# Two transformer stacks with mixed attention branches, norms and feed-forward layers

A Trainium2 kernel in Tile, and a series of changes to it. Each change is traced through the code, then its result is given.

The kernel runs a 256 by 1024 activation, kept in SBUF as two 128-row tiles `self.x`, through two layers of one block, a norm, and two layers of a second block, and stores it by DMA. Weights stream into "wr" tiles over the sync queue, and `split` divides most of them into a high and a low float32r part, so that TensorE builds each product with a split weight from three matmuls into PSUM. PSUM holds two tags of four slots, "acc" and "at"; ScalarE and VectorE evacuate them into SBUF tiles such as the 2 KiB "g2" tiles. The adaptive shifts and gates are computed by closures in `self.todo`, which `fill` pops between other work. Tile derives the semaphores from the recorded accesses, and a new tile of a tag whose slots are all held waits until an earlier tile's last access has freed one.

## The inputs

The reference program's inputs, by name, type and shape:

~~~text
x: float32 [1, 256, 1024]
c: float32 [1, 1024]
positions: int32 [1, 256]
w_ada: float32 [2, 1024, 6144]
b_ada: float32 [2, 6144]
norm1_g: float32 [2, 1024]
norm2_g: float32 [2, 1024]
w_in: float32 [2, 1024, 7200]
q_norm_g: float32 [2, 768]
w_uq: float32 [2, 768, 768]
kv_norm_g: float32 [2, 256]
w_ukv: float32 [2, 256, 1024]
w_o_mla: float32 [2, 512, 1024]
w_o_sb: float32 [2, 512, 1024]
w_o_moba: float32 [2, 512, 1024]
w_out: float32 [2, 1024, 1024]
w_ff1: float32 [2, 1024, 4096]
w_ff2: float32 [2, 4096, 1024]
final_norm_g: float32 [1024]
positions_2: int32 [1, 256]
attn_pre_norm_2: float32 [2, 1024]
attn_post_norm_2: float32 [2, 1024]
ffn_pre_norm_2: float32 [2, 1024]
ffn_post_norm_2: float32 [2, 1024]
w_in_2: float32 [2, 1024, 2844]
b_forget_2: float32 [2, 4]
b_nsa_gate_2: float32 [2, 24]
cmp_pos_k_2: float32 [2, 32, 64]
cmp_w1_k_2: float32 [2, 2048, 256]
cmp_w2_k_2: float32 [2, 256, 64]
cmp_pos_v_2: float32 [2, 32, 64]
cmp_w1_v_2: float32 [2, 2048, 256]
cmp_w2_v_2: float32 [2, 256, 64]
w_out_2: float32 [2, 1024, 1024]
w_up_2: float32 [2, 1024, 5632]
conv_w_2: float32 [2, 3, 5632]
conv_b_2: float32 [2, 5632]
w_down_2: float32 [2, 2816, 1024]
~~~

## The kernel

This version passes the check below. Parts that the changes do not touch are left out, as marked.

~~~python
import math
import numpy as np
import concourse.bass as bass
import concourse.tile as tile
from concourse import mybir
F32 = mybir.dt.float32
I32 = mybir.dt.int32
R = mybir.dt.float32r
AF = mybir.ActivationFunctionType
OP = mybir.AluOpType
AX = mybir.AxisListType.X
P = 128
S = 256
D = 1024
EPS = 1e-6
BIG = 1e30
THETA = 500000.0
FFC = 22
def shape_consts():
    p = np.arange(P)[:, None]
    f = np.arange(P)[None, :]
    out = {}
# ... lines 23 to 25 left out
    def count(q, k):
        d = q - k
        ok = d >= 0
        return (ok & (d <= 128)).astype(int) + (ok & (d % 4 == 0) & (d <= 512)) + (ok & (d % 16 == 0) & (d <= 2048))
    def dil(q, k):
        n = count(q, k)
        return np.where(n > 0, -np.log(np.maximum(n, 1)), BIG)
# ... lines 33 to 45 left out
    inv16 = THETA ** (-np.arange(0, 16, 2) / 16.0)
    first, second = np.concatenate([inv32, inv16] * 2), np.concatenate([inv16] * 2)
    out["inv"] = np.repeat(np.concatenate([first, second])[None, :], P, 0)
    off = np.concatenate([[0.0] * 24, [0.5] * 24] * 2 + [[0.0] * 8, [0.5] * 8] * 2)
    out["half"] = np.repeat(off[None, :], P, 0)
    return {k: np.ascontiguousarray(v, np.float32) for k, v in out.items()}
CONST_AT = {}
_at = 0
for _k, _v in shape_consts().items():
    CONST_AT[_k] = (_at, _v.shape[1])
    _at += _v.shape[1]
CONST_W = _at
def const_array():
    return np.ascontiguousarray(np.concatenate(list(shape_consts().values()), 1), np.float32)
class Net:
    def __init__(self, tc, ctx, T, out):
        self.tc, self.nc, self.T, self.out = tc, tc.nc, T, out
        pool = lambda **k: ctx.enter_context(tc.tile_pool(**k))
        self.cp = pool(name="cp", bufs=1)
        self.wp = pool(name="wp", bufs=3)
        self.sp = pool(name="sp", bufs=2)
        self.bp = None
        self.phase = "init"
        self.nw = 4
        self.mods, self.todo = {}, []
        self.pp = pool(name="pp", bufs=4, space=bass.MemoryType.PSUM)
        self.n = 0
    def nm(self, s):
        self.n += 1
        return f"{s}.{self.phase}_{self.n}"
    def t(self, tag, shape, dt=F32, bufs=2):
        return self.sp.tile(list(shape), dt, name=self.nm(tag), tag=tag, bufs=bufs)
    def b(self, tag, shape, dt=F32, bufs=1):
        return self.bp.tile(list(shape), dt, name=self.nm(tag), tag=tag, bufs=bufs)
    def g2(self, shape=(P, 512), dt=F32):
        return self.sp.tile(list(shape), dt, name=self.nm("g2"), tag="g2", bufs=6)
    def at(self):
        return self.pp.tile([P, 512], F32, name=self.nm("at"), tag="at", bufs=4)
    def acc(self):
        return self.pp.tile([P, 512], F32, name=self.nm("acc"), tag="acc", bufs=4)
    def act(self, out, in_, func=AF.Copy, **k):
        return self.nc.scalar.activation(out, in_, func, **k)
    def tt(self, out, a, b, op):
        return self.nc.vector.tensor_tensor(out, a, b, op=op)
    def ts(self, out, a, s1, op0, s2=None, op1=None):
        if op1 is None:
            return self.nc.vector.tensor_scalar(out, a, s1, None, op0=op0)
        return self.nc.vector.tensor_scalar(out, a, s1, s2, op0=op0, op1=op1)
    def stt(self, out, a, s, b, op0, op1):
        return self.nc.vector.scalar_tensor_tensor(out, a, s, b, op0=op0, op1=op1)
    def mm(self, out, l, r, start, stop):
        self.nc.tensor.matmul(out, l, r, start=start, stop=stop)
    def split(self, H, L, src):
        self.act(H, src)
        self.tt(L, src, H.bitcast(F32), OP.subtract)
    def wload(self, parts, kc, n):
        raw = self.wp.tile([P, kc, n], F32, name=self.nm("wr"), tag="wr", bufs=3)
        for sl, ap in parts:
            self.nc.sync.dma_start(raw[sl], ap)
        return raw
    def granule(self, raw):
        shape = [P] + list(raw.shape[1:])
        H = self.wp.tile(shape, R, name=self.nm("wh"), tag="wh", bufs=self.nw)
        L = self.wp.tile(shape, R, name=self.nm("wl"), tag="wl", bufs=self.nw)
        self.split(H, L, raw)
        return H, L
    def wsplit(self, raw, kc, n):
        out = []
        step = max(1, 1024 // n)
        for a in range(0, kc, step):
            m = min(step, kc - a)
            H, L = self.granule(raw[:, a:a + m, :])
            out += [(H[:, i, :], L[:, i, :]) for i in range(m)]
        return out
    def piece(self, W, k0, kc, c0, n):
        src = W[k0 * P:(k0 + kc) * P, c0:c0 + n].rearrange("(k p) c -> p k c", p=P)
        return self.wload([(slice(0, P), src)], kc, n)
    def weights(self, W, k0, kc, c0, n):
        return self.wsplit(self.piece(W, k0, kc, c0, n), kc, n)
    def mm3_rows(self, out, x, xk, w, wk, n, t, first, last, c0=0):
        xs = slice(t * P, (t + 1) * P)
        (xh, xl), (wh, wl) = x, w[wk]
        self.mm(out, xh[:, xk, xs], wh[:, c0:c0 + n], first, False)
        self.mm(out, xh[:, xk, xs], wl[:, c0:c0 + n], False, False)
        self.mm(out, xl[:, xk, xs], wh[:, c0:c0 + n], False, last)
    def mm3_cols(self, out, x, xk, w, wk, first, last):
        (xh, xl), (wh, wl) = x, w
        self.mm(out, wh[:, wk, :], xh[:, xk, :], first, False)
        self.mm(out, wh[:, wk, :], xl[:, xk, :], False, False)
        self.mm(out, wl[:, wk, :], xh[:, xk, :], False, last)
    def rows_product(self, x, x0, K, W, c0, n, evac):
        step = 4 if n > 256 else 8
        ps = [self.acc() for _ in range(2)]
        for k0 in range(0, K, step):
            kc = min(step, K - k0)
            w = self.weights(W, k0, kc, c0, n)
            for t in range(2):
                for k in range(kc):
                    self.mm3_rows(ps[t][:, :n], x, x0 + k0 + k, w, k, n, t, k0 + k == 0, k0 + k == K - 1)
        for t in range(2):
            evac(t, ps[t][:, :n])
    def cols_product(self, x, K, W, c0, psum=None):
        raw = self.piece(W, 0, K, c0, 256)
        ps = (psum or self.acc)()
        for m in range(2):
            w = self.granule(raw[:, :, m * P:(m + 1) * P])
            for k in range(K):
                self.mm3_cols(ps[:, m * S:(m + 1) * S], x, k, w, k, k == 0, k == K - 1)
        return ps
    def out_product(self, acc, x, xk, w, first, last):
        for k in range(len(w)):
            for t in range(2):
                for h in range(2):
                    self.mm3_rows(acc[t][h], x, xk + k, w, k, 512, t, first and k == 0, last and k == len(w) - 1, h * 512)
    def new_acc(self):
        return [[self.acc() for _ in range(2)] for _ in range(2)]
    def setup(self):
        nc, cp = self.nc, self.cp
        nc.scalar.preload_act_table_set("natural_log_exp_and_others")
        cst = cp.tile([P, CONST_W], F32, name="cst", tag="cst")
        nc.scalar.dma_start(cst, self.T["consts"])
        self.c = {k: cst[:, a:a + w] for k, (a, w) in CONST_AT.items()}
        self.ident = self.c["ident"]
        self.eps = cp.tile([P, 1], F32, name="eps", tag="eps")
        nc.vector.memset(self.eps, EPS)
        self.one = cp.tile([P, 1], F32, name="one", tag="one")
        nc.vector.memset(self.one, 1.0)
        self.x = []
        for t in range(2):
            xt = cp.tile([P, D], F32, name=f"x{t}", tag=f"x{t}")
            nc.scalar.dma_start(xt, self.T["x"][0, t * P:(t + 1) * P, :])
            self.x.append(xt)
    def columns(self):
        T, nc = self.T, self.nc
        self.col = {}
        for tag, names in (("col0", ("norm1_g", "norm2_g", "b_ada")),
# ... lines 182 to 184 left out
            for n in names:
                m = T[n].shape[0] * T[n].shape[1] // P
                nc.gpsimd.dma_start(st[at:at + m, :], T[n].rearrange("l (k p) -> (l k) p", p=P))
                spans.append((n, at, m))
                at += m
            ps = self.at()
            nc.tensor.transpose(ps[:, 0:at], st[0:at, :], self.ident[0:at, 0:at])
            col = self.cp.tile([P, at], F32, name=tag, tag=tag)
# ... lines 193 to 195 left out
    def rope_tables(self):
        nc, cp = self.nc, self.cp
        N = 128
# ... lines 199 to 216 left out
        def rnd(x):
            self.ts(x, x, magic, OP.add)
            self.ts(x, x, -magic, OP.add)
# ... lines 220 to 238 left out
        for name, at, step, s0, c0, half in (("rt0", 0, 48, 0, 24, 16), ("rt1", 0, 48, 16, 40, 8), ("rt2", 96, 16, 0, 8, 8)):
            CS = cp.tile([P, 2, half], F32, name=name + "c", tag=name + "c")
            SN = cp.tile([P, 2, 2, half], F32, name=name + "s", tag=name + "s")
            v = q[:, at:at + 2 * step].rearrange("p (t n) -> p t n", t=2)
            nc.vector.tensor_copy(CS, v[:, :, c0:c0 + half])
            nc.vector.tensor_copy(SN[:, :, 1, :], v[:, :, s0:s0 + half])
            self.ts(SN[:, :, 0, :], v[:, :, s0:s0 + half], -1.0, OP.mult)
            tabs.append((CS, SN, half))
        self.rope_mla, self.rope_mb, self.rope_2 = tabs
    def rope(self, x1, x2, g, tab, t):
        CS, SN, half = tab
        cos = CS[:, t, None, :].to_broadcast([P, g, half])
        nsn = SN[:, t, None, 0, :].to_broadcast([P, g, half])
        sn = SN[:, t, None, 1, :].to_broadcast([P, g, half])
        a = self.t("ropea", [P, g, half], F32, 1)
        b = self.t("ropeb", [P, g, half], F32, 1)
        self.tt(a, x2, nsn, OP.mult)
        self.tt(b, x1, sn, OP.mult)
        self.tt(x1, x1, cos, OP.mult)
        self.tt(x2, x2, cos, OP.mult)
        self.tt(x1, x1, a, OP.add)
        self.tt(x2, x2, b, OP.add)
    def bcast(self, src, n, tag="mod", bufs=2):
        b = (self.b if tag == "bcs" else self.t)(tag, [P, n], F32, bufs)
        self.nc.gpsimd.dma_start(b, src[None, :].to_broadcast([P, n]))
        return b
    def rstd(self, parts, width, junk):
        ss = self.t("ss", [P, 8], F32, 4)
        for i, (a, j) in enumerate(zip(parts, junk)):
            self.act(j, a, AF.Square, accum_out=ss[:, i:i + 1])
        if len(parts) == 2:
            self.tt(ss[:, 0:1], ss[:, 0:1], ss[:, 1:2], OP.add)
        self.act(ss[:, 2:3], ss[:, 0:1], AF.Ln, scale=1.0 / width, bias=self.eps)
# ... lines 272 to 277 left out
        return ss[:, 6:7]
    def to_hT(self, H, L, src, t, gain, shift=None):
        n = src.shape[1] // P
        for a in range(0, n, 4):
            b = min(n, a + 4)
            ps = self.at()
            h = self.g2((P, 4, P))
            for i in range(a, b):
                self.nc.tensor.transpose(ps[:, (i - a) * P:(i - a + 1) * P], src[:, i * P:(i + 1) * P], self.ident)
            for i in range(a, b):
                o, p = h[:, i - a, :], ps[:, (i - a) * P:(i - a + 1) * P]
                g = gain[:, i:i + 1]
                if i % 2:
                    if shift is None:
                        self.act(o, p, AF.Copy, scale=g)
                    else:
                        self.act(o, p, AF.Identity, scale=g, bias=shift[:, i:i + 1])
                elif shift is None:
                    self.ts(o, p, g, OP.mult)
                else:
                    self.ts(o, p, g, OP.mult, shift[:, i:i + 1], OP.add)
            sl = (slice(None), slice(a, b), slice(t * P, (t + 1) * P))
            self.split(H[sl], L[sl], h[:, 0:b - a, :])
    def norm_hT(self, gain, shift=None):
        H = self.t("hTh", [P, 8, S], R, 1)
        L = self.t("hTl", [P, 8, S], R, 1)
        for t in range(2):
            xn = self.t("xn", [P, D], F32, 2)
            r = self.rstd([self.x[t]], D, [xn])
            self.ts(xn, self.x[t], r, OP.mult)
            self.to_hT(H, L, xn, t, gain, shift)
        return H, L
    def softmax_heads(self, qT, kT, mask, rscale=None, guard=False):
        ps = self.at()
        self.mm(ps[:, 0:P], qT[:, 0:P], kT[:, 0:P], True, True)
# ... lines 313 to 333 left out
        return pT
    def av(self, out, v, pT, first, last):
        self.mm(out, v(0), pT[:, 0:S], first, False)
        self.mm(out[:, P:S], v(1), pT[:, S:3 * P], False, last)
    def attend(self, heads, oT, chunk):
        H, L = oT
        ps = self.at()
        for j, branches in enumerate(heads):
            o = ps[64 * j:64 * j + 64, 0:S]
            for i, (qT, kT, mask, v, rs, guard) in enumerate(branches):
                pT = self.softmax_heads(qT, kT, mask, rs, guard)
                self.av(o, v, pT, i == 0, i == len(branches) - 1)
        self.split(H[:, chunk, :], L[:, chunk, :], ps[:, 0:S])
    def new_oT(self, n=4):
        return self.b("oTh", [P, n, S], R, 2), self.b("oTl", [P, n, S], R, 2)
    def transpose_rows(self, dst, src, t, scale=None):
        n = len(dst)
        for a in range(0, n, 4):
            b = min(n, a + 4)
            ps = self.acc()
            for i in range(a, b):
                self.nc.tensor.transpose(ps[:, (i - a) * P:(i - a + 1) * P], src[:, i * P:(i + 1) * P], self.ident)
            for i in range(a, b):
                self.act(dst[i][:, t * P:(t + 1) * P], ps[:, (i - a) * P:(i - a + 1) * P], scale=1.0 if scale is None else scale)
    def c_act(self):
        nc = self.nc
# ... lines 360 to 368 left out
        crep = self.cp.tile([P, 8, 32], F32, name="crep", tag="crep")
        nc.vector.memset(crep, 0.0)
        nc.vector.tensor_copy(crep[:, :, 0], ps[:, 0:8])
        self.crep = crep
    def want(self, l, j, rows=False, gain=None):
        T, cell = self.T, {}
        def half(h, psum):
            if not cell:
                cell["o"] = self.bcast(T["b_ada"][l, j * D:(j + 1) * D], D) if rows else self.t("modc", [P, 8], F32, 8)
                self.mods[l, j] = cell["o"]
            out = cell["o"]
            c0 = j * D + h * 512
            ps = psum()
            for k0 in (0, 4):
                raw = self.piece(T["w_ada"][l], k0, 4, c0, 512)
                for g in range(4):
                    self.mm(ps[32 * g:32 * g + 32, :], self.crep[:, k0 + g, :], raw[:, g, :], k0 == 0, k0 == 4)
            part = self.g2()
            self.act(part, ps)
            o = psum()
            if rows:
                self.mm(o, self.c["quad"], part, True, True)
                sl = slice(h * 512, (h + 1) * 512)
                self.tt(out[:, sl], out[:, sl], o, OP.add)
                return
            for i in range(4):
                self.mm(o[:, i:i + 1], part[:, i * P:(i + 1) * P], self.c["quad"][:, 0:1], True, True)
            at, sl = 8 * j + 4 * h, slice(4 * h, 4 * h + 4)
            self.tt(out[:, sl], o[:, 0:4], self.col["b_ada"][l][:, at:at + 4], OP.add)
            if gain is not None:
                self.stt(out[:, sl], out[:, sl], 1.0, self.col[gain][l][:, sl], OP.add, OP.mult)
        self.todo += [lambda p: half(0, p), lambda p: half(1, p)]
    def residual_gate(self, t, acc, gate):
        for h in range(2):
            sl = slice(h * 512, (h + 1) * 512)
            tmp = self.g2()
            self.tt(tmp, acc[h], gate[:, sl], OP.mult)
            self.tt(self.x[t][:, sl], self.x[t][:, sl], tmp, OP.add)
    def stick_head(self, qT, kT, v, out):
        c = self.c
        ps = self.at()
        self.mm(ps[:, 0:S], kT[:, 0:P], qT, True, True)
        self.mm(ps[:, S:3 * P], kT[:, P:S], qT[:, P:S], True, True)
        zm = self.t("s", [P, 3 * P], F32, 3)
        self.tt(zm, ps[:, :3 * P], c["zmask"], OP.add)
        e = self.t("fm", [P, 3 * P], F32, 2)
        self.act(e, zm, AF.Abs)
        self.act(e, e, AF.Exp, scale=-1.0)
        self.act(e, e, AF.Ln, bias=self.one)
        self.stt(e, zm, 0.0, e, OP.max, OP.add)
        rp = self.at()
        self.mm(rp[:, 0:S], c["tri"], e[:, 0:S], True, False)
        self.mm(rp[:, P:S], c["upper"][:, P:S], e[:, S:3 * P], False, True)
        self.mm(rp[:, S:3 * P], c["tri"], e[:, S:3 * P], True, True)
        self.tt(zm, zm, rp[:, :3 * P], OP.subtract)
        aT = self.t("pT", [P, 3 * P], F32, 2)
        self.act(aT, zm, AF.Exp)
        self.av(out, v, aT, True, True)
    def branch_merge(self, l, hT, gc, oT, W, merged, first, psum, on_pair=None):
        for i in range(4):
            z = self.cols_product(hT, 8, self.T["w_in"][l], gc + i * 256, psum)
            e = self.g2()
            self.sigmoid(e, z)
            o = self.cols_product(oT, 4, W, i * 256, psum)
            dst = merged[:, 2 * i:2 * i + 2, :].rearrange("p a b -> p (a b)")
            if first:
                self.tt(dst, o, e, OP.mult)
            else:
                self.tt(e, o, e, OP.mult)
                self.tt(dst, dst, e, OP.add)
            if on_pair is not None:
                on_pair(i, dst)
    def sigmoid(self, e, z):
        self.act(e, z, AF.Exp, scale=-1.0)
        self.ts(e, e, 1e18, OP.min)
        self.act(e, e, AF.Ln, bias=self.one[0:e.shape[0]])
        self.act(e, e, AF.Exp, scale=-1.0)
    def fill(self, n=1, psum=None):
        for _ in range(n):
            if self.todo:
                ph, self.phase = self.phase, "ada"
                self.todo.pop(0)(psum or self.acc)
                self.phase = ph
    def block1_layer(self, l, bp):
        nc, T = self.nc, self.T
        self.bp = bp
        W = T["w_in"][l]
        B1, A1 = self.mods[l, 0], self.mods[l, 1]
        self.phase = "n1"
        hT = self.norm_hT(A1, B1)
        vt = lambda: self.b("v", [P, 2, 512], F32, 3)
        self.want(l, 2, True)
        self.want(l, 3)
        self.want(l, 4, gain="norm2_g")
# ... lines 463 to 467 left out
        for i in range(3):
            self.rows_product(hT, 0, 8, W, i * 352, 352,
                              lambda t, ps, i=i: self.act(lat[t][:, i * 352:(i + 1) * 352], ps))
        lh = self.b("qkT", [P, 8, S], R, 4)
        ll = self.b("qkT", [P, 8, S], R, 4)
# ... lines 473 to 498 left out
            def evac(t, ps, part=part):
                row = self.g2()
                self.act(row[:, 0:384], ps)
                rv = row[:, 0:384].rearrange("p (g d) -> p g d", d=96)
                self.rope(rv[:, :, 64:80], rv[:, :, 80:96], 4, self.rope_mla, t)
                pt = self.acc()
                for i in range(4):
                    nc.tensor.transpose(pt[0:96, i * P:(i + 1) * P], rv[:, i, :], self.ident)
                self.act(qT[0:96, 4 * part:4 * part + 4, t * P:(t + 1) * P],
                         pt[0:96, :].rearrange("p (k c) -> p k c", c=P), scale=-1.0 / math.sqrt(96.0))
            self.rows_product(latT, 0, 6, T["w_uq"][l], 384 * part, 384, evac)
        for part in range(2):
            def evac(t, ps, part=part):
                row = self.g2()
                pv = ps.rearrange("p (g d) -> p g d", d=P)
                rv = row[:, 0:384].rearrange("p (g d) -> p g d", d=96)
                self.act(rv[:, :, 0:64], pv[:, :, 0:64])
                nc.vector.tensor_copy(rv[:, :, 64:96], lat[t][:, None, 1024:1056].to_broadcast([P, 4, 32]))
                self.act(v_la[:, t, 256 * part:256 * part + 256].rearrange("p (g d) -> p g d", d=64), pv[:, :, 64:128])
                pt = self.acc()
                for i in range(4):
                    nc.tensor.transpose(pt[0:96, i * P:(i + 1) * P], rv[:, i, :], self.ident)
                self.act(kT[0:96, 4 * part:4 * part + 4, t * P:(t + 1) * P],
                         pt[0:96, :].rearrange("p (k c) -> p k c", c=P))
# ... lines 523 to 532 left out
        v_mb = vt()
        self.rows_product(hT, 0, 8, W, 3616, 512, lambda t, ps: self.act(v_mb[:, t, :], ps))
        self.fill()
        qkm = self.b("qkT", [P, 8, S], F32, 4)
        for part in range(2):
            def evac(t, ps, part=part):
                row = self.g2()
                self.act(row, ps)
                rv = row.rearrange("p (g d) -> p g d", d=64)
                self.rope(rv[:, :, 0:8], rv[:, :, 8:16], 8, self.rope_mb, t)
                self.transpose_rows([qkm[:, 4 * part + i, :] for i in range(4)], row, t, -0.125 if part == 0 else None)
            self.rows_product(hT, 0, 8, W, 2592 + 512 * part, 512, evac)
            self.fill()
        cm = self.c["cmask"]
        self.phase = "laa"
        o_la = self.new_oT()
        for i in range(4):
            self.attend([[(qT[0:96, 2 * i + j, :], kT[0:96, 2 * i + j, :], cm,
                           lambda t, h=2 * i + j: v_la[:, t, h * 64:h * 64 + 64], None, False)] for j in range(2)], o_la, i)
        self.phase = "mg1"
        merged = self.b("merged", [P, 8, S], F32, 1)
        self.branch_merge(l, hT, 5152, o_sb, T["w_o_sb"][l], merged, True, self.acc)
        self.fill(2)
        self.phase = "mba"
        o_mb = self.new_oT()
        for i in range(4):
            self.attend([[(qkm[64 * j:64 * j + 64, i, :], qkm[64 * j:64 * j + 64, 4 + i, :], cm,
                           lambda t, h=2 * i + j: v_mb[:, t, h * 64:h * 64 + 64], None, False)] for j in range(2)], o_mb, i)
        self.phase = "mg2"
        self.branch_merge(l, hT, 4128, o_la, T["w_o_mla"][l], merged, False, self.acc)
        self.fill(20)
        self.phase = "wout"
        gate1 = self.mods[l, 2]
        acc = self.new_acc()
        def out_pair(i, dst):
            mh = self.g2((P, 2, S), R)
            ml = self.g2((P, 2, S), R)
            self.split(mh.rearrange("p a b -> p (a b)"), ml.rearrange("p a b -> p (a b)"), dst)
            self.out_product(acc, (mh, ml), 0, self.weights(T["w_out"][l], 2 * i, 2, 0, D), i == 0, i == 3)
        self.branch_merge(l, hT, 6176, o_mb, T["w_o_moba"][l], merged, False, self.at, out_pair)
        for t in range(2):
            self.residual_gate(t, acc[t], gate1)
    def block1_ffn(self, l):
        T = self.T
        self.want(l, 5, True)
        self.phase = "n2"
        hT = self.norm_hT(self.mods[l, 4], self.mods[l, 3])
        self.phase = "ff"
        acc = self.new_acc()
        for i in range(16):
            z = self.cols_product(hT, 8, T["w_ff1"][l], i * 256, self.at)
            u = self.g2()
            self.act(u, z, AF.Relu)
            self.tt(u, u, u, OP.mult)
            fh = self.g2((P, 2, S), R)
            fl = self.g2((P, 2, S), R)
            self.split(fh.rearrange("p a b -> p (a b)"), fl.rearrange("p a b -> p (a b)"), u)
            self.out_product(acc, (fh, fl), 0, self.weights(T["w_ff2"][l], 2 * i, 2, 0, D), i == 0, i == 15)
            if i in (4, 8):
                self.fill(1, self.at)
        for t in range(2):
            self.residual_gate(t, acc[t], self.mods[l, 5])
    def final_norm(self):
        g = self.bcast(self.T["final_norm_g"], D)
        for t in range(2):
            junk = self.t("xn", [P, D], F32, 2)
            r = self.rstd([self.x[t]], D, [junk])
            self.stt(self.x[t], self.x[t], r, g, OP.mult, OP.mult)
    def post_norm(self, acc, g):
        for t in range(2):
            junk = self.t("xn", [P, D], F32, 2)
            r = self.rstd(acc[t], D, [junk[:, 0:512], junk[:, 512:1024]])
            for h in range(2):
                sl = slice(h * 512, (h + 1) * 512)
                tmp = self.g2()
                self.stt(tmp, acc[t][h], r, g[:, sl], OP.mult, OP.mult)
                self.tt(self.x[t][:, sl], self.x[t][:, sl], tmp, OP.add)
    def compress(self, l, kv, row, pos, w1, win_out):
# ... lines 611 to 628 left out
        for g in range(2):
            src = k2[:, g, 0:240].rearrange("p (n j) -> p j n", j=16)
            for j0, src in ((0, k2[:, g, 0:240]), (8, k2[:, g, 16:256])):
                sv = src.rearrange("p (n j a) -> p j n a", j=8, a=2)[:, :, :, 0]
# ... lines 633 to 684 left out
    def block2_layer(self, l):
        nc, T = self.nc, self.T
        W = T["w_in_2"][l]
# ... lines 688 to 697 left out
        def evac_q(t, ps):
            row = self.g2()
            self.act(row.rearrange("p (i g d) -> p g i d", i=4, g=2), ps.rearrange("p (g i d) -> p g i d", g=2, i=4))
            rv = row.rearrange("p (g d) -> p g d", d=64)
            self.rope(rv[:, :, 0:8], rv[:, :, 8:16], 8, tab, t)
            self.transpose_rows([nq[:, i, :] for i in range(4)], row, t, -0.125)
# ... lines 704 to 718 left out
        def evac_w(t, ps):
            row = self.g2()
            self.act(row[:, 0:280], ps)
            rv = row[:, 0:128].rearrange("p (g d) -> p g d", d=64)
            self.rope(rv[:, :, 0:8], rv[:, :, 8:16], 2, tab, t)
            self.transpose_rows([nq[:, 5, :]], row[:, 0:128], t)
            nc.vector.tensor_copy(v_n[:, t, 128:256], row[:, 128:256])
            gt = gates[:, t, :]
            self.tt(gt, row[:, 256:280], bg, OP.add)
            self.act(gt, gt, AF.Exp, scale=-1.0)
            self.ts(gt, gt, 1.0, OP.add)
            nc.vector.reciprocal(gt, gt)
# ... lines 731 to 770 left out
        for i in range(4):
            ps = self.at()
            for j in range(2):
                o = ps[64 * j:64 * j + 64, 0:S]
                r = slice(64 * j, 64 * j + 64)
                h = 4 * j + i
                self.mm(o, vb[:, 2 * i + j, :], pcT, True, False)
                for b in range(2):
                    gs = gates.rearrange("p t (h b) -> p t h b", b=3)[:, :, h, 1 + b]
                    pT = self.softmax_heads(nq[r, i, :], nq[r, 4 + b, :], c["cmask"], gs, True)
                    self.av(o, lambda t: v_n[:, t, 128 * b + 64 * j:128 * b + 64 * j + 64], pT, False, b == 1)
            self.split(mix[0][:, 2 + i, :], mix[1][:, 2 + i, :], ps[:, 0:S])
        self.phase = "fxp"
        fqk = self.b("qkT", [P, 8, S], F32, self.nqk)
        for i in range(2):
            ps = self.cols_product(hT, 8, W, i * 256)
            self.act(fqk[:, 2 * i:2 * i + 2, :].rearrange("p a b -> p (a b)"), ps, scale=-0.125 if i == 0 else 1.0)
        bf = self.bcast(T["b_forget_2"][l], 4, "bcs", 2)
        lf = self.b("lf", [P, 2, 4], F32, 1)
        def evac_f(t, ps):
            self.act(v_n[:, t, 256:512], ps[:, 0:256])
            self.tt(lf[:, t, :], ps[:, 256:260], bf, OP.add)
        self.rows_product(hT, 0, 8, W, 512, 260, evac_f)
        lf2 = lf.rearrange("p t h -> p (t h)")
        la = self.b("lfa", [P, 8], F32, 1)
        self.act(la, lf2, AF.Abs)
        self.act(la, la, AF.Exp, scale=-1.0)
        self.act(la, la, AF.Ln, bias=self.one)
        self.stt(lf2, lf2, 0.0, la, OP.min, OP.subtract)
        def fox_mask(h):
            cp = self.at()
            self.mm(cp[:, 0:S], lf[:, 0, h:h + 1].to_broadcast([P, P]), c["upper"], True, False)
            self.mm(cp[:, P:S], lf[:, 1, h:h + 1].to_broadcast([P, P]), c["upper"][:, 0:P], False, True)
            m = self.t("fm", [P, 3 * P], F32, 2)
            self.tt(m[:, 0:P], cp[:, 0:P], c["cmask"][:, 0:P], OP.add)
            self.tt(m[:, P:3 * P], cp[:, 0:S], c["cmask"][:, P:3 * P], OP.add)
            return m
        self.phase = "fxa"
        for i in range(2):
            heads = []
            for j in range(2):
                h, r = 2 * i + j, slice(64 * j, 64 * j + 64)
                heads.append([(fqk[r, i, :], fqk[r, 2 + i, :], fox_mask(h),
                               lambda t, h=h: v_n[:, t, 256 + h * 64:320 + h * 64], None, True)])
            self.attend(heads, mix, i)
        self.phase = "dip"
        def evac_d(t, ps):
            row = self.g2()
            self.act(row, ps)
            rv = row.rearrange("p (g d) -> p g d", d=64)
            self.rope(rv[:, :, 0:8], rv[:, :, 8:16], 8, tab, t)
            self.transpose_rows([fqk[:, 4 + i, :] for i in range(2)], row[:, 0:256], t, -0.125)
            self.transpose_rows([fqk[:, 6 + i, :] for i in range(2)], row[:, 256:512], t)
        self.rows_product(hT, 0, 8, W, 2076, 512, evac_d)
        self.rows_product(hT, 0, 8, W, 2588, 256, lambda t, ps: self.act(v_d[:, t, 0:256], ps))
        self.phase = "dia"
        for i in range(2):
            self.attend([[(fqk[64 * j:64 * j + 64, 4 + i, :], fqk[64 * j:64 * j + 64, 6 + i, :], c["dmask"],
                           lambda t, h=2 * i + j: v_d[:, t, h * 64:h * 64 + 64], None, True)] for j in range(2)], mix, 6 + i)
        self.phase = "wo2"
        pg = self.bcast(T["attn_post_norm_2"][l], D)
        acc = self.new_acc()
        Wo = T["w_out_2"][l]
        order = [2, 3, 4, 5, 0, 1, 6, 7]
        for n in range(0, 8, 2):
            a = order[n]
            if 2 <= a < 6:
                parts = [(slice(64 * j, 64 * j + 64),
                          Wo[256 + 256 * j + 64 * (a - 2):256 + 256 * j + 64 * a, :].rearrange("(k p) c -> p k c", p=64))
                         for j in range(2)]
                w = self.wsplit(self.wload(parts, 2, D), 2, D)
            else:
                w = self.weights(Wo, a, 2, 0, D)
            self.out_product(acc, mix, a, w, n == 0, n == 6)
        self.post_norm(acc, pg)
        self.phase = "cw"
        cw = self.b("cw", [P, 4, 44], F32, 1)
        for half in range(2):
            cr = self.b("cr", [88, P], F32, 1)
            if half == 0:
                nc.gpsimd.dma_start(cr, T["conv_w_2"][l, 0:2].rearrange("j (c p) -> (j c) p", p=P))
            else:
                nc.gpsimd.dma_start(cr[0:44], T["conv_w_2"][l, 2].rearrange("(c p) -> c p", p=P))
                nc.gpsimd.dma_start(cr[44:88], T["conv_b_2"][l].rearrange("(c p) -> c p", p=P))
            ps = self.at()
            nc.tensor.transpose(ps[:, 0:88], cr, self.ident[0:88, 0:88])
            nc.vector.tensor_copy(cw[:, 2 * half:2 * half + 2, :].rearrange("p a b -> p (a b)"), ps[:, 0:88])
        self.phase = "n4"
        hT = self.norm_hT(self.col["ffn_pre_norm_2"][l])
        pg = self.bcast(T["ffn_post_norm_2"][l], D)
        acc = self.new_acc()
        self.phase = "ff2"
        def conv(dst, ps, chunk):
            for m in range(2):
                d = dst[:, m * S:(m + 1) * S]
                u = ps[:, m * S:(m + 1) * S]
                ch = chunk + m
                self.act(d, u, AF.Identity, scale=cw[:, 2, ch:ch + 1], bias=cw[:, 3, ch:ch + 1])
                self.stt(d[:, 1:S], u[:, 0:S - 1], cw[:, 1, ch:ch + 1], d[:, 1:S], OP.mult, OP.add)
                self.stt(d[:, 2:S], u[:, 0:S - 2], cw[:, 0, ch:ch + 1], d[:, 2:S], OP.mult, OP.add)
        for i in range(11):
            ca = self.g2()
            cb = self.g2()
            conv(ca, self.cols_product(hT, 8, T["w_up_2"][l], i * 256, self.at), 2 * i)
            conv(cb, self.cols_product(hT, 8, T["w_up_2"][l], 2816 + i * 256, self.at), 22 + 2 * i)
            e = self.g2()
            self.sigmoid(e, ca)
            self.tt(ca, ca, cb, OP.mult)
            self.tt(ca, ca, e, OP.mult)
            fh = self.g2((P, 2, S), R)
            fl = self.g2((P, 2, S), R)
            self.split(fh.rearrange("p a b -> p (a b)"), fl.rearrange("p a b -> p (a b)"), ca)
            self.out_product(acc, (fh, fl), 0, self.weights(T["w_down_2"][l], 2 * i, 2, 0, D), i == 0, i == 10)
        self.post_norm(acc, pg)
    def store(self):
        for t in range(2):
            self.nc.sync.dma_start(self.out[0, t * P:(t + 1) * P, :], self.x[t])
def network(tc, T, out, layers1=(0, 1), final=True, layers2=(0, 1)):
    from contextlib import ExitStack
    with ExitStack() as ctx:
        n = Net(tc, ctx, T, out)
# ... lines 892 to 895 left out
        n.columns()
        for l in layers1:
            if (l, 0) not in n.mods:
                n.want(l, 0)
                n.want(l, 1, gain="norm1_g")
                n.fill(4)
            with tc.tile_pool(name="b1", bufs=1) as bp:
                n.block1_layer(l, bp)
            n.block1_ffn(l)
        if final:
            n.final_norm()
        n.nqk = 2
        with tc.tile_pool(name="b2", bufs=1) as n.bp:
            for l in layers2:
                n.block2_layer(l)
        n.store()
_INS = ["x", "c", "positions", "w_ada", "b_ada", "norm1_g", "norm2_g", "w_in", "q_norm_g", "w_uq", "kv_norm_g",
        "w_ukv", "w_o_mla", "w_o_sb", "w_o_moba", "w_out", "w_ff1", "w_ff2", "final_norm_g", "positions_2",
        "attn_pre_norm_2", "attn_post_norm_2", "ffn_pre_norm_2", "ffn_post_norm_2", "w_in_2", "b_forget_2",
        "b_nsa_gate_2", "cmp_pos_k_2", "cmp_w1_k_2", "cmp_w2_k_2", "cmp_pos_v_2", "cmp_w1_v_2", "cmp_w2_v_2",
        "w_out_2", "w_up_2", "conv_w_2", "conv_b_2", "w_down_2"]
_OUT = (1, S, D)
def kernel(**inputs):
    import concourse.bacc as _bacc
    from concourse.bass_utils import run_bass_kernel_spmd as _run
    nc = _bacc.Bacc("TRN2", target_bir_lowering=False, num_devices=1)
    arrays, T = {}, {}
    for name in _INS:
        a = np.ascontiguousarray(inputs[name])
        arrays[f"in_{name}_dram"] = a
        T[name] = nc.dram_tensor(f"in_{name}_dram", a.shape, mybir.dt.from_np(a.dtype), kind="ExternalInput").ap()
    a = const_array()
    arrays["in_consts_dram"] = a
    T["consts"] = nc.dram_tensor("in_consts_dram", a.shape, F32, kind="ExternalInput").ap()
    out = nc.dram_tensor("out_0_dram", _OUT, F32, kind="ExternalOutput").ap()
    with tile.TileContext(nc) as tc:
        network(tc, T, out)
    r = _run(nc, [arrays], core_ids=[0])
    return r.results[0]["out_0_dram"]
~~~

## The check

Each version is built for the chip and then run in the instruction-level simulator with its race detector on. The run must end, and the outputs must be finite and agree with the reference within bounds. A version can fail by a data race (a PSUM bank conflict among them), a semaphore race, a deadlock, NaN or inf, wrong values, a read of memory that it has not written, or a refusal by the build. The simulator fills memory that was never written with NaN and refuses most reads of bytes that still belong to an earlier tile. Tile gives a tile its slot at its first write; tiles of one tag take their slots in the order in which the code first writes them, while other ready work may be reordered; a deadlock over slots is found when the kernel is built.

## Change 1, to the kernel above

~~~diff
--- before.py
+++ after.py
@@ -157,6 +157,23 @@
             for t in range(2):
                 for h in range(2):
                     self.mm3_rows(acc[t][h], x, xk + k, w, k, 512, t, first and k == 0, last and k == len(w) - 1, h * 512)
+    def weight_pool(self, name, nw):
+        from contextlib import contextmanager
+        @contextmanager
+        def scope():
+            old = self.wq, self.nw, self.gp, self.ng
+            with self.tc.tile_pool(name=name, bufs=1, reuse_waits="tile") as p:
+                self.wq, self.nw, self.gp, self.ng = p, nw, p, 6
+                yield
+                self.wq, self.nw, self.gp, self.ng = old
+        return scope()
+    def out_tail(self, acc, pieces, first, last):
+        for t in range(2):
+            for n, (x, xk, w) in enumerate(pieces):
+                for k in range(len(w)):
+                    for h in range(2):
+                        self.mm3_rows(acc[t][h], x, xk + k, w, k, 512, t, first and n == k == 0,
+                                      last and n == len(pieces) - 1 and k == len(w) - 1, h * 512)
     def new_acc(self):
         return [[self.acc() for _ in range(2)] for _ in range(2)]
     def setup(self):
@@ -258,7 +275,7 @@
         self.tt(x2, x2, cos, OP.mult)
         self.tt(x1, x1, a, OP.add)
         self.tt(x2, x2, b, OP.add)
-    def bcast(self, src, n, tag="mod", bufs=2):
+    def bcast(self, src, n, tag="mod", bufs=1):
         b = (self.b if tag == "bcs" else self.t)(tag, [P, n], F32, bufs)
         self.nc.gpsimd.dma_start(b, src[None, :].to_broadcast([P, n]))
         return b
~~~

This change adds the methods weight_pool and out_tail to Net, with no call to either in the diff, and lowers the default bufs of bcast from 2 to 1. Two things are to be checked: whether each "mod" tile has had its last read before the next "mod" tile must take the single slot, and whether no executed path needs the attributes wq, gp and ng, which __init__ does not set.

Each printed "mod" tile is [P, 1024] F32, 4 KiB per partition. Both halves of `want(l, 2, True)` share one tile through `cell`. They are popped by `self.fill(20)` or earlier, and `self.residual_gate(t, acc[t], gate1)` reads the tile last. The next request is the first half of `self.want(l, 5, True)`, popped at `i == 4` in `block1_ffn`, after that read in the code; its own last read is the `residual_gate` closing `block1_ffn`. After the layers come `g`, read in `final_norm`, and each `pg`, read by its `post_norm` before the next `bcast`. No last read needs a later "mod" tile, so the one slot always comes free, and the next DMA waits for that release. The printed call with "bcs" passes 2 itself.

`old = self.wq, self.nw, self.gp, self.ng` is evaluated only on entering `weight_pool`, which no printed line calls. `wload` and `granule` still use `self.wp` and `self.nw`, both set in `__init__`, and `g2` keeps `self.sp` and `bufs=6`. The missing attributes are never looked up.

Verdict: it passes the check.

Result: the version passed the check.

## Change 2, to the kernel above

~~~diff
--- before.py
+++ after.py
@@ -78,7 +78,7 @@
     def b(self, tag, shape, dt=F32, bufs=1):
         return self.bp.tile(list(shape), dt, name=self.nm(tag), tag=tag, bufs=bufs)
     def g2(self, shape=(P, 512), dt=F32):
-        return self.sp.tile(list(shape), dt, name=self.nm("g2"), tag="g2", bufs=6)
+        return self.sp.tile(list(shape), dt, name=self.nm("g2"), tag="g2", bufs=8)
     def at(self):
         return self.pp.tile([P, 512], F32, name=self.nm("at"), tag="at", bufs=4)
     def acc(self):
@@ -372,20 +372,20 @@
         self.crep = crep
     def want(self, l, j, rows=False, gain=None):
         T, cell = self.T, {}
-        def half(h, psum):
+        def half(h):
             if not cell:
                 cell["o"] = self.bcast(T["b_ada"][l, j * D:(j + 1) * D], D) if rows else self.t("modc", [P, 8], F32, 8)
                 self.mods[l, j] = cell["o"]
             out = cell["o"]
             c0 = j * D + h * 512
-            ps = psum()
+            ps = self.acc()
             for k0 in (0, 4):
                 raw = self.piece(T["w_ada"][l], k0, 4, c0, 512)
                 for g in range(4):
                     self.mm(ps[32 * g:32 * g + 32, :], self.crep[:, k0 + g, :], raw[:, g, :], k0 == 0, k0 == 4)
             part = self.g2()
             self.act(part, ps)
-            o = psum()
+            o = self.acc()
             if rows:
                 self.mm(o, self.c["quad"], part, True, True)
                 sl = slice(h * 512, (h + 1) * 512)
@@ -397,7 +397,7 @@
             self.tt(out[:, sl], o[:, 0:4], self.col["b_ada"][l][:, at:at + 4], OP.add)
             if gain is not None:
                 self.stt(out[:, sl], out[:, sl], 1.0, self.col[gain][l][:, sl], OP.add, OP.mult)
-        self.todo += [lambda p: half(0, p), lambda p: half(1, p)]
+        self.todo += [lambda: half(0), lambda: half(1)]
     def residual_gate(self, t, acc, gate):
         for h in range(2):
             sl = slice(h * 512, (h + 1) * 512)
@@ -411,7 +411,7 @@
         self.mm(ps[:, S:3 * P], kT[:, P:S], qT[:, P:S], True, True)
         zm = self.t("s", [P, 3 * P], F32, 3)
         self.tt(zm, ps[:, :3 * P], c["zmask"], OP.add)
-        e = self.t("fm", [P, 3 * P], F32, 2)
+        e = self.g2((P, 3 * P))
         self.act(e, zm, AF.Abs)
         self.act(e, e, AF.Exp, scale=-1.0)
         self.act(e, e, AF.Ln, bias=self.one)
@@ -443,11 +443,11 @@
         self.ts(e, e, 1e18, OP.min)
         self.act(e, e, AF.Ln, bias=self.one[0:e.shape[0]])
         self.act(e, e, AF.Exp, scale=-1.0)
-    def fill(self, n=1, psum=None):
+    def fill(self, n=1):
         for _ in range(n):
             if self.todo:
                 ph, self.phase = self.phase, "ada"
-                self.todo.pop(0)(psum or self.acc)
+                self.todo.pop(0)()
                 self.phase = ph
     def block1_layer(self, l, bp):
         nc, T = self.nc, self.T
@@ -589,7 +589,7 @@
             self.split(fh.rearrange("p a b -> p (a b)"), fl.rearrange("p a b -> p (a b)"), u)
             self.out_product(acc, (fh, fl), 0, self.weights(T["w_ff2"][l], 2 * i, 2, 0, D), i == 0, i == 15)
             if i in (4, 8):
-                self.fill(1, self.at)
+                self.fill()
         for t in range(2):
             self.residual_gate(t, acc[t], self.mods[l, 5])
     def final_norm(self):
@@ -801,7 +801,7 @@
             cp = self.at()
             self.mm(cp[:, 0:S], lf[:, 0, h:h + 1].to_broadcast([P, P]), c["upper"], True, False)
             self.mm(cp[:, P:S], lf[:, 1, h:h + 1].to_broadcast([P, P]), c["upper"][:, 0:P], False, True)
-            m = self.t("fm", [P, 3 * P], F32, 2)
+            m = self.g2((P, 3 * P))
             self.tt(m[:, 0:P], cp[:, 0:P], c["cmask"][:, 0:P], OP.add)
             self.tt(m[:, P:3 * P], cp[:, 0:S], c["cmask"][:, P:3 * P], OP.add)
             return m
~~~

This change raises g2 to eight slots, moves the "fm" tiles of stick_head and fox_mask into it, and makes half take its PSUM tiles from acc in every fill. Two things are to be checked: whether the eight g2 slots fit in SBUF and cover all tiles live together, and whether half can get acc slots in block1_ffn while the tiles of new_acc are live.

A "g2" slot is 512 F32, 2 KiB, so two more cost 4 KiB per partition, and the two "fm" slots given up return 2 x 1.5 KiB; `sp` grows by 1 KiB. `stick_head` adds one `e` per head and an `attend` call in "fxa" adds two `m` tiles, out of eight slots. The stop lies in PSUM.

Tag "acc" has `bufs=4`, and `new_acc` in `block1_ffn` makes 2 x 2 tiles, which take all four slots. Their last read is `self.tt(tmp, acc[h], gate[:, sl], OP.mult)` in `residual_gate`, with `self.mods[l, 5]` as the gate.

At `i == 4` in layer 0, `self.fill()` runs the first half of that gate. Its `ps = self.acc()` is a fifth tile. Without `ps` there is no `part`, no `o`, and no add into `out`; without that add `residual_gate` cannot read, and no "acc" slot comes free. The circle is closed. Around it, the two `raw` pieces hold two of three "wr" slots, and later "g2" tiles queue behind `part`.

Verdict: it deadlocks.

Result: the version deadlocked.

~~~text
DeadlockException: Deadlock detected!
Tile mod.ada_1577_9185 (needed by I-9186, InstDMACopy from kernel.py::263) is waiting for a slot of tag 'mod' of pool 'sp' (bufs=2); all of that tag's slots are held by mod.ada_734_4186, mod.ada_989_5807.
Tile acc.ada_735_4188 (needed by I-4191, InstMatmult from kernel.py::97) is waiting for a slot of tag 'acc' of pool 'pp' (bufs=4); all of that tag's slots are held by acc.ff_660_3682, acc.ff_661_3683, acc.ff_662_3684, acc.ff_663_3685.
Tile wr.ff_777_4472 (needed by I-4473, InstDMACopy from kernel.py::104) is waiting for a slot of tag 'wr' of pool 'wp' (bufs=3); all of that tag's slots are held by wr.ada_736_4189, wr.ada_737_4195, wr.ff_768_4406.
[cut]
~~~

## Change 3, on top of change 1

~~~diff
--- before.py
+++ after.py
@@ -62,11 +62,11 @@
         self.tc, self.nc, self.T, self.out = tc, tc.nc, T, out
         pool = lambda **k: ctx.enter_context(tc.tile_pool(**k))
         self.cp = pool(name="cp", bufs=1)
-        self.wp = pool(name="wp", bufs=3)
+        self.wq = pool(name="wp", bufs=3)
         self.sp = pool(name="sp", bufs=2)
         self.bp = None
         self.phase = "init"
-        self.nw = 4
+        self.nw, self.gp, self.ng = 4, self.sp, 4
         self.mods, self.todo = {}, []
         self.pp = pool(name="pp", bufs=4, space=bass.MemoryType.PSUM)
         self.n = 0
@@ -77,8 +77,10 @@
         return self.sp.tile(list(shape), dt, name=self.nm(tag), tag=tag, bufs=bufs)
     def b(self, tag, shape, dt=F32, bufs=1):
         return self.bp.tile(list(shape), dt, name=self.nm(tag), tag=tag, bufs=bufs)
+    def b2(self, shape=(P, 512), dt=F32):
+        return self.sp.tile(list(shape), dt, name=self.nm("f2"), tag="f2", bufs=4)
     def g2(self, shape=(P, 512), dt=F32):
-        return self.sp.tile(list(shape), dt, name=self.nm("g2"), tag="g2", bufs=6)
+        return self.gp.tile(list(shape), dt, name=self.nm("g2"), tag="g2", bufs=self.ng)
     def at(self):
         return self.pp.tile([P, 512], F32, name=self.nm("at"), tag="at", bufs=4)
     def acc(self):
@@ -99,14 +101,14 @@
         self.act(H, src)
         self.tt(L, src, H.bitcast(F32), OP.subtract)
     def wload(self, parts, kc, n):
-        raw = self.wp.tile([P, kc, n], F32, name=self.nm("wr"), tag="wr", bufs=3)
+        raw = self.wq.tile([P, kc, n], F32, name=self.nm("wr"), tag="wr", bufs=3)
         for sl, ap in parts:
             self.nc.sync.dma_start(raw[sl], ap)
         return raw
     def granule(self, raw):
         shape = [P] + list(raw.shape[1:])
-        H = self.wp.tile(shape, R, name=self.nm("wh"), tag="wh", bufs=self.nw)
-        L = self.wp.tile(shape, R, name=self.nm("wl"), tag="wl", bufs=self.nw)
+        H = self.wq.tile(shape, R, name=self.nm("wh"), tag="wh", bufs=self.nw)
+        L = self.wq.tile(shape, R, name=self.nm("wl"), tag="wl", bufs=self.nw)
         self.split(H, L, raw)
         return H, L
     def wsplit(self, raw, kc, n):
@@ -442,7 +444,7 @@
         self.act(aT, zm, AF.Exp)
         self.av(out, v, aT, True, True)
     def branch_merge(self, l, hT, gc, oT, W, merged, first, psum, on_pair=None):
-        for i in range(4):
+        def pair(i):
             z = self.cols_product(hT, 8, self.T["w_in"][l], gc + i * 256, psum)
             e = self.g2()
             self.sigmoid(e, z)
@@ -453,8 +455,11 @@
             else:
                 self.tt(e, o, e, OP.mult)
                 self.tt(dst, dst, e, OP.add)
-            if on_pair is not None:
-                on_pair(i, dst)
+            return on_pair(i, dst) if on_pair else None
+        if on_pair:
+            return pair
+        for i in range(4):
+            pair(i)
     def sigmoid(self, e, z):
         self.act(e, z, AF.Exp, scale=-1.0)
         self.ts(e, e, 1e18, OP.min)
@@ -582,11 +587,9 @@
         gate1 = self.mods[l, 2]
         acc = self.new_acc()
         def out_pair(i, dst):
-            mh = self.g2((P, 2, S), R)
-            ml = self.g2((P, 2, S), R)
-            self.split(mh.rearrange("p a b -> p (a b)"), ml.rearrange("p a b -> p (a b)"), dst)
-            self.out_product(acc, (mh, ml), 0, self.weights(T["w_out"][l], 2 * i, 2, 0, D), i == 0, i == 3)
-        self.branch_merge(l, hT, 6176, o_mb, T["w_o_moba"][l], merged, False, self.at, out_pair)
+            return self.split_pair(dst)
+        up = self.branch_merge(l, hT, 6176, o_mb, T["w_o_moba"][l], merged, False, self.at, out_pair)
+        self.pipeline(4, up, lambda i: self.weights(T["w_out"][l], 2 * i, 2, 0, D), acc)
         for t in range(2):
             self.residual_gate(t, acc[t], gate1)
     def block1_ffn(self, l):
@@ -596,19 +599,37 @@
         hT = self.norm_hT(self.mods[l, 4], self.mods[l, 3])
         self.phase = "ff"
         acc = self.new_acc()
-        for i in range(16):
+        def up(i):
             z = self.cols_product(hT, 8, T["w_ff1"][l], i * 256, self.at)
             u = self.g2()
             self.act(u, z, AF.Relu)
             self.tt(u, u, u, OP.mult)
-            fh = self.g2((P, 2, S), R)
-            fl = self.g2((P, 2, S), R)
-            self.split(fh.rearrange("p a b -> p (a b)"), fl.rearrange("p a b -> p (a b)"), u)
-            self.out_product(acc, (fh, fl), 0, self.weights(T["w_ff2"][l], 2 * i, 2, 0, D), i == 0, i == 15)
+            return self.split_pair(u)
+        def w2(i):
+            return self.weights(T["w_ff2"][l], 2 * i, 2, 0, D)
+        with self.weight_pool("wff", 5):
+            self.pipeline(16, up, w2, acc)
+        for t in range(2):
+            self.residual_gate(t, acc[t], self.mods[l, 5])
+    def split_pair(self, u):
+        fh = self.b2((P, 2, S), R)
+        fl = self.b2((P, 2, S), R)
+        self.split(fh.rearrange("p a b -> p (a b)"), fl.rearrange("p a b -> p (a b)"), u)
+        return fh, fl
+    def pipeline(self, n, up, w2, acc):
+        f = up(0)
+        held = []
+        for i in range(n):
+            g = up(i + 1) if i + 1 < n else None
+            w = w2(i)
+            if i < n - 2:
+                self.out_product(acc, f, 0, w, i == 0, False)
+            else:
+                held.append((f, 0, w))
+            f = g
             if i in (4, 8):
                 self.fill(1, self.at)
-        for t in range(2):
-            self.residual_gate(t, acc[t], self.mods[l, 5])
+        self.out_tail(acc, held, n <= 2, True)
     def final_norm(self):
         g = self.bcast(self.T["final_norm_g"], D)
         for t in range(2):
@@ -860,10 +881,12 @@
                 w = self.weights(Wo, a, 2, 0, D)
             self.out_product(acc, mix, a, w, n == 0, n == 6)
         self.post_norm(acc, pg)
+    def block2_ffn(self, l):
+        nc, T = self.nc, self.T
         self.phase = "cw"
-        cw = self.b("cw", [P, 4, 44], F32, 1)
+        cw = self.t("cw", [P, 4, 44], F32, 1)
         for half in range(2):
-            cr = self.b("cr", [88, P], F32, 1)
+            cr = self.g2((88, P))
             if half == 0:
                 nc.gpsimd.dma_start(cr, T["conv_w_2"][l, 0:2].rearrange("j (c p) -> (j c) p", p=P))
             else:
@@ -885,9 +908,8 @@
                 self.act(d, u, AF.Identity, scale=cw[:, 2, ch:ch + 1], bias=cw[:, 3, ch:ch + 1])
                 self.stt(d[:, 1:S], u[:, 0:S - 1], cw[:, 1, ch:ch + 1], d[:, 1:S], OP.mult, OP.add)
                 self.stt(d[:, 2:S], u[:, 0:S - 2], cw[:, 0, ch:ch + 1], d[:, 2:S], OP.mult, OP.add)
-        for i in range(11):
-            ca = self.g2()
-            cb = self.g2()
+        def up(i):
+            ca, cb = self.g2(), self.g2()
             conv(ca, self.cols_product(hT, 8, T["w_up_2"][l], i * 256, self.at), 2 * i)
             conv(cb, self.cols_product(hT, 8, T["w_up_2"][l], 2816 + i * 256, self.at), 22 + 2 * i)
             e = self.g2()
~~~

This change renames wp to wq, adds the tag "f2", runs block 1's paired products through pipeline and out_tail, and moves block 2's feed-forward code into block2_ffn with an inner up. Two things are to be checked: whether "wh", "wl" and "f2" have slots for everything held until out_tail, and whether network still executes block 2's whole feed-forward for each layer.

In "wout" `pipeline` has n = 4, `self.nw` is 4 and "f2" has four slots. Each `split_pair` takes two "f2" slots, and each `weights` call of two 1024-wide chunks takes two "wh" and two "wl". Steps 2 and 3 are held for `out_tail`: four "f2", four "wh", four "wl". `up(3)` precedes `w2(2)`, so its granules come before the held ones. In `block1_ffn` the held set is the same size against five weight slots. The slots suffice.

`block2_layer` now ends at the first `self.post_norm(acc, pg)`, because `def block2_ffn(self, l):` is inserted after it. The loop in `network` is unchanged: `for l in layers2:` calls only `n.block2_layer(l)`. For both layers the convolution, the eleven up and down steps and the second post-norm are never traced, so `self.x` goes to `store` without either feed-forward residual.

Inside `block2_ffn` the former loop is only `def up(i):`, never called, leaving `acc` unwritten before `post_norm`. That second fault is not met, since the method is not entered. The stored output is finite and wrong.

Verdict: it gives wrong values.

Result: the version gave wrong values.

~~~text
output 0 (1, 256, 1024): relative error 6.712e-01 (under 2e-2 is asked for); farthest at (0, 27, 832): 3.2197201251983643 for 10.538591384887695
~~~

## Change 4, to the kernel above

This one passes the check and is taken as given; later changes start from it.

~~~diff
--- before.py
+++ after.py
@@ -78,7 +78,7 @@
     def b(self, tag, shape, dt=F32, bufs=1):
         return self.bp.tile(list(shape), dt, name=self.nm(tag), tag=tag, bufs=bufs)
     def g2(self, shape=(P, 512), dt=F32):
-        return self.sp.tile(list(shape), dt, name=self.nm("g2"), tag="g2", bufs=6)
+        return self.sp.tile(list(shape), dt, name=self.nm("g2"), tag="g2", bufs=8)
     def at(self):
         return self.pp.tile([P, 512], F32, name=self.nm("at"), tag="at", bufs=4)
     def acc(self):
@@ -411,7 +411,7 @@
         self.mm(ps[:, S:3 * P], kT[:, P:S], qT[:, P:S], True, True)
         zm = self.t("s", [P, 3 * P], F32, 3)
         self.tt(zm, ps[:, :3 * P], c["zmask"], OP.add)
-        e = self.t("fm", [P, 3 * P], F32, 2)
+        e = self.g2((P, 3 * P))
         self.act(e, zm, AF.Abs)
         self.act(e, e, AF.Exp, scale=-1.0)
         self.act(e, e, AF.Ln, bias=self.one)
@@ -801,7 +801,7 @@
             cp = self.at()
             self.mm(cp[:, 0:S], lf[:, 0, h:h + 1].to_broadcast([P, P]), c["upper"], True, False)
             self.mm(cp[:, P:S], lf[:, 1, h:h + 1].to_broadcast([P, P]), c["upper"][:, 0:P], False, True)
-            m = self.t("fm", [P, 3 * P], F32, 2)
+            m = self.g2((P, 3 * P))
             self.tt(m[:, 0:P], cp[:, 0:P], c["cmask"][:, 0:P], OP.add)
             self.tt(m[:, P:3 * P], cp[:, 0:S], c["cmask"][:, P:3 * P], OP.add)
             return m
~~~

## Change 5, on top of change 4

~~~diff
--- before.py
+++ after.py
@@ -385,7 +385,7 @@
                     self.mm(ps[32 * g:32 * g + 32, :], self.crep[:, k0 + g, :], raw[:, g, :], k0 == 0, k0 == 4)
             part = self.g2()
             self.act(part, ps)
-            o = psum()
+            o = self.acc()
             if rows:
                 self.mm(o, self.c["quad"], part, True, True)
                 sl = slice(h * 512, (h + 1) * 512)
~~~

This change makes half in want take its second PSUM tile, o, from self.acc instead of from the psum argument, while ps still comes from psum. Two things are to be checked: whether an "acc" slot can become free for o when block1_ffn calls fill with self.at, and whether both halves of mods[l, 5] are written before residual_gate reads them.

In `block1_ffn`, `acc = self.new_acc()` makes 2 x 2 tiles of tag "acc", whose `bufs=4` they exhaust. They take the sums of all sixteen steps and are last read by `self.tt(tmp, acc[h], gate[:, sl], OP.mult)` in `residual_gate`. At `i == 4` of layer 0, `self.fill(1, self.at)` runs the first half of `self.want(l, 5, True)`. Its `ps` gets an "at" slot, its eight matmuls run, and `self.act(part, ps)` follows. Then `o = self.acc()` asks for a fifth "acc" tile, which can be written only after one of the four has been read for the last time.

`want` queues two halves, and the fills at steps 4 and 8 pop one each, so both adds into `self.mods[l, 5]` stand before `residual_gate` in the code, and its reads depend on them. The first half's add, `self.tt(out[:, sl], out[:, sl], o, OP.add)`, needs `o`. So `o` waits for a slot, the slot for `residual_gate`, `residual_gate` for the gate, and the gate for `o`. Even with all sixteen sums complete, nothing in this circle can move.

Verdict: it deadlocks.

Result: the version deadlocked.

~~~text
DeadlockException: Deadlock detected!
Tile mod.ada_1577_9185 (needed by I-9186, InstDMACopy from kernel.py::263) is waiting for a slot of tag 'mod' of pool 'sp' (bufs=2); all of that tag's slots are held by mod.ada_734_4186, mod.ada_989_5807.
Tile acc.ada_739_4203 (needed by I-4204, InstMatmult from kernel.py::97) is waiting for a slot of tag 'acc' of pool 'pp' (bufs=4); all of that tag's slots are held by acc.ff_660_3682, acc.ff_661_3683, acc.ff_662_3684, acc.ff_663_3685.
Tile wh.lap_934_5487 (needed by I-5489, InstActivation from kernel.py::87) is waiting for a slot of tag 'wh' of pool 'wp' (bufs=4); all of that tag's slots are held by wh.lap_922_5415, wh.lap_924_5419, wh.lap_927_5449, wh.lap_929_5453.
[cut]
~~~
